# A change to a kernel

A Trainium2 kernel in raw Bass. Each change is traced through the code before it is run; then its result is given, and at the end why.

## The inputs

From the reference program:

~~~python
D_MODEL = 1024
BATCH = 1
SEQ = 256
DEPTH = 1
N_FOX_HEADS = 8
FOX_HEAD_DIM = 64
FOX_WIDTH = N_FOX_HEADS * FOX_HEAD_DIM
N_DIFF_HEADS = 4
DIFF_QK_DIM = 64
DIFF_V_DIM = 2 * DIFF_QK_DIM
DIFF_QK_WIDTH = N_DIFF_HEADS * 2 * DIFF_QK_DIM
DIFF_WIDTH = N_DIFF_HEADS * DIFF_V_DIM
MIX_WIDTH = FOX_WIDTH + DIFF_WIDTH
IN_SIZES = (FOX_WIDTH, FOX_WIDTH, FOX_WIDTH, N_FOX_HEADS,
            DIFF_QK_WIDTH, DIFF_QK_WIDTH, DIFF_WIDTH)
IN_WIDTH = sum(IN_SIZES)
IN_SPLITS = tuple(int(v) for v in np.cumsum(IN_SIZES)[:-1])
ROPE_THETA = 500000.0
ROPE_DIM = DIFF_QK_DIM // 4
D_FF = 2816
FFN_RESIDUAL_WEIGHT = 0.5
Q_BLOCK = 128
RMS_EPS = 1e-6
HG_HEADS = 8
HG_DK = 128
HG_DV = 128
HG_WIDTH = HG_HEADS * HG_DK
HG_CHUNK = 64
AT_HEADS = 8
AT_DH = 128
AT_WIDTH = AT_HEADS * AT_DH
MOBA_BLOCK = 256
MOBA_TOPK = 3
Q_CHUNK = 16
REL_BUCKETS = 32
REL_MAX_DIST = 128
D_FF_2 = -(-8 * D_MODEL // (3 * 256)) * 256
N_BRANCH = 2
NORM_EPS = 1e-6
IN_COLS = sum(IN_SIZES_2)
def setup_inputs(seed=0):
    out = dict(first_inputs(seed))
    for name, value in second_inputs(seed + 1).items():
        if name != "x":
            out[name + "_2"] = value
    return out
def setup_inputs(seed=0):
    import zlib
    import numpy as np
    out = dict(_drawn_inputs(seed))
    spreads = {}
    factors = {'ffn1_post_g': 3.858,
     'mix_post_g': 3.547,
     'fox_forget_b': 8.0,
     'diff_lambda_q1': 8.0,
     'diff_subln_g': 4.626,
     'ffn2_pre_g': 5.476,
     'ffn2_post_g': 7.928,
     'attn_norm_g_2': 5.625,
     'hg_out_norm_g_2': 8.0,
     'q_norm_g_2': 8.0,
     'k_norm_g_2': 8.0,
     'rel_bias_table_2': 5.003,
     'ffn_norm_g_2': 5.363}
    for name, (base, spread) in spreads.items():
        noise = np.random.default_rng([zlib.crc32(name.encode()), seed]).standard_normal(out[name].shape)
        drawn = base * np.exp(spread * noise) if base else spread * noise
        out[name] = __import__('jax').numpy.asarray(drawn.astype(out[name].dtype))
    for name, factor in factors.items():
        out[name] = (out[name] * factor).astype(out[name].dtype)
    return out
~~~

## The kernel

This version passes the check below. Parts that the changes do not touch are left out, as marked.

~~~python
from contextlib import ExitStack
import numpy as np
import concourse.bass as bass
from concourse import mybir
F32 = mybir.dt.float32
F32R = mybir.dt.float32r
BF16 = mybir.dt.bfloat16
U8 = mybir.dt.uint8
ALU = mybir.AluOpType
ACT = mybir.ActivationFunctionType
AX = mybir.AxisListType.X
P = 128
S = 256
TT = S // P
D = 1024
KT = D // P
D_FF = 2816
FC = 256
NC = D_FF // FC
BLK = 512
RING = 3
PIECE = 2048
# ... lines 23 to 27 left out
HG_SCALE = float(128) ** -0.5
# ... lines 29 to 33 left out
FQ, FK, FV, DQ, DK, DV, MIX = (512 * n for n in range(7))
FOX_EVEN, FOX_ODD = 5120, 8192
HQ, HF, HI, HG, AQ, AK, AV, G0, G1 = (1024 * n for n in range(9))
# ... lines 37 to 42 left out
N_WIN2 = N_FFN2 + FFN_PIECES
# ... lines 44 to 51 left out
DIFF_FIRST = [(0, 1), (1, 1), (0, 0), (1, 0)]
FILLS = [DIFF_FIRST if u == T_WOUT else BY_HALF if u in (T_FFN1, T_WOUT2) else BY_TILE for u in range(9)]
# ... lines 54 to 59 stand in the diff
FOX_LEAD = (3, 3)
MOBA_BEHIND, MOBA_LAST = (9, 2, 3), (9, 2, 0)
# ... lines 62 to 65 left out
HALF = 64
# ... lines 67 to 69 left out
G_TURN, G_QG, G_KG, G_GAM, G_END = 0, 72, 73, 74, 90
def constants():
    c = np.zeros((P, C_END), np.float32)
    row, col = np.arange(P)[:, None], np.arange(P)[None, :]
# ... lines 74 to 85 left out
        for i, (at, n) in enumerate(((QX, 3 * m), (QY, 2 * m), (QZ, m))):
# ... lines 87 to 95 left out
def per(ap, m):
    n = ap.shape[1]
    return ap.rearrange("p (k o) -> p k o", o=1).to_broadcast([ap.shape[0], n, m])
def build(nc, x_d, wg_d, wu_d, wd_d, win_d, wout_d, win2_d, whg_d, wat_d, wout2_d,
          fixed_d, rows_d, post_d, rel_d, level_d, hot_d, out_d, row_d, skew_d):
    with ExitStack() as ctx:
        def sb(name, shape, dt=F32):
            return ctx.enter_context(nc.sbuf_tensor(name, shape, dt))
        def sem(name):
            return ctx.enter_context(nc.semaphore(name))
# ... lines 106 to 113 left out
        act_in = sb("act_in", [P, KT, 2, S], F32R)
        act_hi, act_lo = act_in[:, :, 0, :], act_in[:, :, 1, :]
        xs = sb("xs", [P, TT, D])
# ... lines 117 to 119 left out
        with nc.sbuf_tensor("proj_rounded", [P, TT, PROJ], F32R) as proj_rounded:
            pass
        proj = sb("proj", [P, TT, PROJ])
# ... lines 123 to 125 left out
        with nc.sbuf_tensor("hg_attn", [P, 3, 8, P], F32) as attnT:
            pass
        q_sb = sb("att_q", [P, 2, S])
        k_sb = sb("att_k", [P, 2, S])
# ... lines 130 to 133 left out
        idn, cols, rest = fixed[:, 0:P], fixed[:, P:P + G_END], fixed[:, P + G_END:P + G_END + C_END - P]
# ... lines 135 to 144 left out
        lb = sb("lb", [P, 8, 8])
# ... lines 146 to 149 left out
        rstd = sb("rstd", [P, 60])
# ... lines 151 to 153 left out
        acc = ctx.enter_context(nc.psum_tensor("acc", [P, TT, 2, BLK], F32))
        gu = ctx.enter_context(nc.psum_tensor("gu", [P, TT, BLK], F32))
        tp = ctx.enter_context(nc.psum_tensor("tp", [P, 2, BLK], F32))
        def block_banks(g):
            b = g - 6
            if b < 6:
# ... lines 160 to 166 stand in the diff
            return ap.rearrange("p (h n) -> p h n", h=n)
        x_in = [sem(f"x_in{i}") for i in range(2 * TT)]
        part_in = [sem(f"part_in{i}") for i in range(4)]
        tile_turned, tile_hi, tile_lo = sem("tile_turned"), sem("tile_hi"), sem("tile_lo")
        part_hi, part_lo, warm_ready, fixed_in = sem("part_hi"), sem("part_lo"), sem("warm_ready"), sem("fixed_in")
        head_in, bias_parts_in, tail_in = sem("head_in"), sem("bias_parts_in"), sem("tail_in")
        raw_in = [sem(f"raw_in{s}") for s in range(RING)]
        hi_ready, lo_ready, piece_used = sem("hi_ready"), sem("lo_ready"), sem("piece_used")
        row_product, row_copied, row_padded = sem("row_product"), sem("row_copied"), sem("row_padded")
        row_out, rows_spread, bias_in, post_in = sem("row_out"), sem("rows_spread"), sem("bias_in"), sem("post_in")
        dve_setup, act_setup = sem("dve_setup"), sem("act_setup")
        src_ready, turn_full, turn_scaled = sem("src_ready"), sem("turn_full"), sem("turn_scaled")
        act_hi_ready, act_lo_ready = sem("act_hi_ready"), sem("act_lo_ready")
        row_sums, head_squares, head_sums = sem("row_sums"), sem("head_squares"), sem("head_sums")
        rstd_ready, pool_step, dve_step = sem("rstd_ready"), sem("pool_step"), sem("dve_step")
# ... lines 182 to 185 left out
        gate_scaled, sil_scaled, rstd_turned, rstd_row = (
            sem("gate_scaled"), sem("sil_scaled"), sem("rstd_turned"), sem("rstd_row"))
        acc_bank, gu_first, x_half, post_mean = sem("acc_bank"), sem("gu_first"), sem("x_half"), sem("post_mean")
        evac_a, evac_d = sem("evac_a"), sem("evac_d")
        gate_rows, gate_copied = sem("gate_rows"), sem("gate_copied")
        gate_product, gate_abs, gate_log = sem("gate_product"), sem("gate_abs"), sem("gate_log")
        log_f_ready, decay_sum, aug_ready, aug_out, aug_in = (
            sem("log_f_ready"), sem("decay_sum"), sem("aug_ready"), sem("aug_out"), sem("aug_in"))
        lb_in, lb_exp, lam_in, lam_exp = sem("lb_in"), sem("lb_exp"), sem("lam_in"), sem("lam_exp")
        roped, moba_normed = sem("roped"), sem("moba_normed")
        qkT_full, qT_ready, kT_ready = sem("qkT_full"), sem("qT_ready"), sem("kT_ready")
        scores_done, logits_ready = sem("scores_done"), sem("logits_ready")
        max_found, nmax_ready, exp_done = sem("max_found"), sem("nmax_ready"), sem("exp_done")
        rden_ready, ratio_ready, mixed = sem("rden_ready"), sem("ratio_ready"), sem("mixed")
# ... lines 200 to 206 stand in the diff
            sem("hg_y"), sem("hg_y0"), sem("hg_built"), sem("hg_spread"), sem("hg_wide"))
        hg_cross, hg_o, hg_gate, hg_out = sem("hg_cross"), sem("hg_o"), sem("hg_gate"), sem("hg_out")
        merge_gates, merged = sem("merge_gates"), sem("merged")
        out_in, last_part = sem("out_in"), sem("last_part")
# ... lines 211 to 219 left out
        def split_weights(k):
            if k in EXTRA:
                return extra_hi[EXTRA[k]], extra_lo[EXTRA[k]]
            return whi[:, k % RING, :], wlo[:, k % RING, :]
# ... lines 224 to 287 left out
        def rows_joined(banks):
            return banks.rearrange("p two (a m) -> p a two m", m=64)
# ... lines 290 to 299 left out
        def turned_place(u, t, h):
            if u in (T_WHG, T_WOUT2):
                return [heads(proj_rounded[:, t, col + h * BLK:col + (h + 1) * BLK], 4) for col in (HF, HG)]
            return [a[:, 4 * h:4 * h + 4, t * P:(t + 1) * P] for a in (act_hi, act_lo)]
        X_TURNS = [T_FFN1, T_WIN, T_FFN2, T_WIN2, T_FFN3]
        def last_hT(h, t):
# ... lines 306 to 311 stand in the diff
            if u == T_WAT:
                return [place(2 * j + a // 2)[:, a % 2, t * P:(t + 1) * P] for place in (attn_hi, attn_lo)]
# ... lines 314 to 316 left out
        for name in ("pre0", "post0", "pre1", "diff", "post1", "pre2", "post2", "pre3", "moba_q", "moba_k", "hg",
# ... lines 318 to 325 left out
        def norm_n(name, t=0):
            return [(m, a) for m, a, *_ in norms].index((name, t)) + 1
# ... lines 328 to 364 left out
        def _(sp):
# ... lines 366 to 375 left out
            def gate_or_up(w, k, r, c):
                dst = raw[:, k % RING, :].rearrange("p (k n) -> p k n", k=KT)
                load(k, r, [(dst[:, 4 * a:4 * a + 4, :],
                             w.rearrange("(k p) n -> p k n", p=P)[:, 4 * a:4 * a + 4, bass.ds(c * FC, FC)])
                            for a in range(2)])
# ... lines 381 to 421 left out
            def wide(w, k, r, col, j):
                dst = raw[:, k % RING, :].rearrange("p (k n) -> p k n", k=4)
                src = w.rearrange("(k p) n -> p k n", p=P)
                load(k, r, [(dst[:, 2 * a:2 * a + 2, :], src[:, 4 * j + 2 * a:4 * j + 2 * a + 2, bass.ds(col, BLK)])
                            for a in range(2)])
# ... lines 427 to 433 left out
            def post_gain(m):
                if m:
                    sp.wait_ge(x_half, 2 * TT * m)
                else:
                    sp.wait_ge(dve_setup, 1)
                sp.dma_start(post[:, :], post_d[m:m + 1, :].to_broadcast([P, D])).then_inc(post_in, 16)
            ffn(0, N_FFN1)
            post_gain(0)
            for n, group in enumerate(WIN_GROUPS):
                for b in range(3):
                    for j in range(2):
                        wide(win_d, N_WIN + 6 * n + 2 * b + j, 0, group * (3 * BLK + 8) + b * BLK, j)
            post_gain(1)
# ... lines 447 to 453 stand in the diff
            two_blocks(wout2_d, N_WOUT2, BY_J)
            ffn(2, N_FFN3)
            for t in range(TT):
                for b in range(2):
                    for c in range(2 if t and b else 1):
                        sp.wait_ge(x_half, bank_n(4, t, b) + c)
                        at = slice(b * BLK + c * S, b * BLK + (c + 1) * S) if t and b else slice(b * BLK, (b + 1) * BLK)
                        sp.dma_start(out_d[t * P:(t + 1) * P, at], x[:, t, at]).then_inc(out_in, 16)
            sp.wait_ge(out_in, 16 * (2 * TT + 1))
        @block.tensor
        def _(pe):
# ... lines 465 to 470 left out
            def half(k, r, banks, j, t, u=None, tiles=range(4), first_j=0, after_first=None):
                if t == 0 and tiles[0] == 0:
                    pe.wait_ge(lo_ready, k + 1 + 3 * r)
                w_hi, w_lo = (w.rearrange("p (k n) -> p k n", k=4) for w in split_weights(k))
                for a in tiles:
                    hi, lo = stationary(u, t, j, a)
# ... lines 477 to 479 left out
                if t and tiles[-1] == 3:
                    mm.then_inc(piece_used, 1)
                return mm
            def wide(k, r, banks, j):
                half(k, r, banks, j, 0)
                half(k, r, banks, j, 1)
# ... lines 486 to 493 stand in the diff
                    block_half(n0, g0, q // 4, [q % 4])
            def turn_by_rows(banks, a, src):
                for n in range(2):
                    at = slice(64 * n, 64 * n + 64)
                    mm = pe.transpose(banks[:, n, 64 * a:64 * a + 64], src[at, :], idn[at, at])
                return mm
# ... lines 500 to 520 left out
            def first_block():
# ... lines 522 to 533 left out
                def product(j, t, a, rests=None):
                    w_hi, w_lo = (w.rearrange("p (k n) -> p k n", k=4)[:, a, :] for w in split_weights(j))
                    hi, lo = (place[:, a, :] for place in turned_place(u, t, j))
# ... lines 537 to 599 left out
            def ffn(f, n0, u_next):
# ... lines 601 to 617 left out
                def features(k, r, banks):
                    pe.wait_ge(lo_ready if k != n0 + 2 else hi_ready, k + 1 + 3 * r)
                    w_hi, w_lo = (w.rearrange("p (k n) -> p k n", k=KT) for w in split_weights(k))
                    for a in range(2):
                        for i in range(KT):
                            both = act_in[:, i, :, :].rearrange("p a n -> p (a n)")
# ... lines 624 to 631 left out
                def down(k, r, hT, first, t, ends=False):
                    if t == 0:
                        pe.wait_ge(lo_ready, k + 1 + 3 * r)
                    w_hi, w_lo = (w.rearrange("p (k n) -> p k n", k=2) for w in split_weights(k))
# ... lines 636 to 642 left out
                def last_down(k, t):
                    if t == 0:
                        pe.wait_ge(lo_ready, k + 1)
                    w_hi, w_lo = (w.rearrange("p (k n) -> p k n", k=2) for w in split_weights(k))
                    for b in range(2):
# ... lines 648 to 655 left out
                        for a in range(2):
                            mm = three(acc[:, t, b, :], *of_last(a, t), w_hi[:, a, b * BLK:(b + 1) * BLK],
                                       w_lo[:, a, b * BLK:(b + 1) * BLK], start=False, stop=a == 1)
                            if a:
                                mm.then_inc(piece_used if t and b else acc_bank, 1)
# ... lines 661 to 665 left out
                    return tuple(last_hT(h, t)[:, a, :] for h in (act_hi, act_lo))
                features(n0 + 2, 0, tp)
# ... lines 668 to 674 stand in the diff
                with pe.Fori(2, NC - 1) as c:
                    pe.wait_ge(gate_sum, s0 + 2 * (c - 1))
                    features(n0 + 5, c - 2, tp)
# ... lines 678 to 685 left out
                half(k + 1, 0, tp, 1, 0).then_inc(gu_first, 1)
# ... lines 687 to 698 left out
            def turn_qk(p):
                kind, i = pair(p)
                for n in range(2):
                    for h in range(2 if kind == 2 else 1):
                        for t in range(TT):
                            col = ((FQ, FK)[n] + i * P, (DQ, DK)[n] + i * P, (AQ, AK)[n] + i * S + h * P)[kind]
                            mm = pe.transpose(turned[:, n, h * S + t * P:h * S + (t + 1) * P], proj[:, t, col:col + P], idn)
                mm.then_inc(qkT_full, 1)
            def scores(p):
# ... lines 708 to 720 left out
                if kind == 1:
# ... lines 722 to 728 left out
                    both = mask16.rearrange("p (o n) -> p o n", o=1).to_broadcast([P, 2, P])
# ... lines 730 to 744 left out
                if kind == 0:
                    both = mask16.rearrange("p (o n) -> p o n", o=1).to_broadcast([P, 2, P])
# ... lines 747 to 771 left out
            def values(p):
# ... lines 773 to 775 left out
                for h in range(1 if kind == 1 else 2):
                    wid = 64 if kind == 0 else P
                    col = (FV + i * P + 64 * h, DV + i * P, AV + i * S + h * P)[kind]
# ... lines 779 to 792 left out
            def diff_and_fox():
# ... lines 794 to 828 left out
                for p in range(4, 8):
# ... lines 830 to 832 left out
                    if p == 4:
                        pe.wait_ge(evac_a, 6)
                        pe.wait_ge(evac_d, 6)
# ... lines 836 to 843 left out
                    products(FOX_BEHIND[p][1])
            def q_at(t, h):
# ... lines 846 to 861 stand in the diff
                        at = slice(a * HALF, (a + 1) * HALF)
                        mm = pe.matmul(acc[at, t, 0, h * HALF:(h + 1) * HALF], k_at(t, h)[:, at], q_at(t, h)[:, at],
                                       start=True, stop=True)
                mm.then_inc(hg_prod, 1)
            def hg_four(r, t):
                pe.wait_ge(hg_built, TT * r + t + 1)
                pe.wait_ge(hg_spread, TT * r + t + 1)
                pe.wait_ge(hg_k, TT * r + t + 1)
# ... lines 870 to 923 left out
            for f in range(KT):
                both = fgw_split[:, f, :, :].rearrange("p a n -> p (a n)")
# ... lines 926 to 954 left out
            half(N_WOUT + 3, 0, wout_banks(1), 0, 1, tiles=[0], first_j=1)
            turn_x_half(T_FFN2, 0)
            half(N_WOUT + 3, 0, wout_banks(1), 0, 1, tiles=[1], first_j=1)
            turn_x_half(T_FFN2, 1)
            half(N_WOUT + 3, 0, wout_banks(1), 0, 1, tiles=[2, 3], first_j=1)
# ... lines 960 to 978 stand in the diff
                    hg_four(0, 0)
                block_half(N_WIN2, 6, h)
                h += 1
            for r in range(N_RADIX):
# ... lines 983 to 989 stand in the diff
            hg_wide_levels()
            block_half(N_WIN2, 6, h + 1)
            h += 2
            hg_across()
            block_half(N_WIN2, 6, h)
# ... lines 995 to 997 left out
            for h in range(h + 2, MOBA_FIRST):
                block_half(N_WIN2, 6, h)
            pe.wait_ge(hg_out, TT)
            pe.wait_ge(moba_normed, 2)
            attention_between(8, N_WIN2, 6, MOBA_FIRST)
            for t in range(TT):
# ... lines 1004 to 1011 stand in the diff
                    filled(T_WHG, 4)
                for j in range(2):
                    half(N_WHG + j, 0, acc[:, :, 0, :], j, t, T_WHG)
            for j in range(2):
                for t in range(TT):
                    half(N_WHG + 2 + j, 0, acc[:, :, 1, :], j, t, T_WHG)
            pe.wait_ge(o_out, 12)
# ... lines 1019 to 1026 stand in the diff
                        pe.wait_ge(src_ready, 2 * TT + 1)
                        fills(T_WOUT2, from_proj(HI), 0, 1)
                    half(N_WAT + 2 + j, 0, tp, j, t, T_WAT)
# ... lines 1030 to 1049 left out
        def _(act):
            def hi(k, r=0):
                act.wait_ge(raw_in[k % RING], landed(k, r))
                if isinstance(r, int) and k >= RING and k not in EXTRA:
                    act.wait_ge(piece_used, slot_former(k) + 1 + 3 * r)
                elif k >= RING and k not in EXTRA:
                    act.wait_ge(piece_used, k - RING + 1 + 3 * r)
                act.activation(split_weights(k)[0], raw[:, k % RING, :], ACT.Copy).then_inc(hi_ready, 1)
# ... lines 1058 to 1099 left out
            def ffn(f, n0, n1):
# ... lines 1101 to 1113 left out
                def hidden(c, a):
                    act.wait_ge(h_ready, h0 + 2 * c + 1 + a)
                    act.activation(hT_hi[:, a, :], hid[:, a, :], ACT.Copy).then_inc(hT_hi_ready, 1)
                act.wait_ge(rstd_ready, norm_n(f"pre{2 * f}", 0))
# ... lines 1118 to 1120 left out
                act.wait_ge(rstd_ready, norm_n(f"pre{2 * f}", 1))
                edge_silu(n0 + 1, 0, 1)
                hi(n0 + 3)
# ... lines 1124 to 1130 stand in the diff
                hi(n0 + 5)
                silu(1, 0)
                silu(1, 1)
                hi(n0 + 6)
                act.wait_ge(piece_used, n0 + 5)
# ... lines 1136 to 1157 left out
            def evac(g, used, dst):
                act.wait_ge(piece_used, used)
                src = block_banks(g)[:, 0, :]
                act.activation(dst, heads(src, 8) if len(dst.shape) == 3 else src, ACT.Copy, scale=rstd[:, 0:1])\
                   .then_inc(evac_a, 1)
            def block_out(n0, g0, h):
                j = h // 2
                if h % 2 and j % 2:
                    b = j // 2
                    evac(g0 + b, n0 + j + 1, win_place(b, 0) if g0 == 0 else proj[:, 0, b * BLK:(b + 1) * BLK])
# ... lines 1168 to 1170 left out
            def after(n0, g0, h):
                block_out(n0, g0, h)
                next_hi(n0, g0, h)
            def q_out(p):
# ... lines 1175 to 1182 left out
                else:
                    act.activation(q_sb[:, :, :], heads(turned[:, 0, :], 2), ACT.Copy,
                                   scale=cols[:, G_QG:G_QG + 1]).then_inc(qT_ready, 1)
# ... lines 1186 to 1214 left out
            def diff_and_fox():
                def first_out(p):
# ... lines 1217 to 1219 left out
                    act.activation(proj[:, 0, MIX + BLK + p * P:MIX + BLK + (p + 1) * P], o_place(p, 0, 0), ACT.Copy,
                                   scale=rden[:, n + 2:n + 3]).then_inc(o_first, 1)
# ... lines 1222 to 1360 left out
            act.activation(lf[:, 3, :, :], lf[:, 2, :, :], ACT.Exp, scale=-1.0).then_inc(gate_log, 1)
# ... lines 1362 to 1370 left out
            hi(N_FFN2 + 1)
            norms_between(1, T_FFN2, N_FFN2)
# ... lines 1373 to 1398 stand in the diff
                    t = MOBA_Q_SQUARES.index(h)
# ... lines 1400 to 1407 stand in the diff
                if r:
                    act.wait_ge(hg_prod, product_n(r - 1, t))
                m = RADIX[r]
                q = in_blocks(proj[:, t, HQ:HQ + D], m)
                for i, at in ((1, QY), (0, QX), (2, QZ)):
                    n = (3 - i) * m
                    place = hg_queries(t)[:, :, at:at + n * HALF // (4 * m)].rearrange("p h (b n) -> p h b n", n=n)
                    ins = act.activation(place[:, :, :, 0:m], q[:, :, :, (i + 1) * m:(i + 2) * m], ACT.Copy)
                    if i == 1:
# ... lines 1417 to 1433 stand in the diff
            def unpack(t):
                act.wait_ge(hg_copied, product_n(N_RADIX - 1, t))
                for a in range(2):
                    at = slice(a * HALF, (a + 1) * HALF)
                    ins = act.activation(attnT[at, 2 * t, :, at], heads(packed(t)[at, :], 8), ACT.Copy)
# ... lines 1439 to 1441 left out
            for t in range(TT):
                act.activation(attnT[0:HALF, 2 * t, :, HALF:P], heads(acc[t * HALF:(t + 1) * HALF, 0, 0, :], 8), ACT.Copy)\
                   .then_inc(hg_wide, 1)
            unpack(1)
# ... lines 1446 to 1453 stand in the diff
            act.activation(attnT[:, 1, :, :], heads(acc[:, 0, :, :].rearrange("p b n -> p (b n)"), 8), ACT.Copy)\
               .then_inc(hg_cross, 1)
            for t in range(TT):
                act.wait_ge(head_sums, head_n("moba_q", t))
                act.activation(xs[:, t, :], proj[:, t, AK:AK + D], ACT.Square).then_inc(head_squares, 1)
# ... lines 1459 to 1465 left out
            for t in range(TT):
                after(N_WIN2, 6, h + 3 + t)
                act.activation(proj[:, t, HF:HF + D], proj[:, t, HG:HG + D], ACT.Sigmoid).then_inc(hg_gate, 1)
            load_table(2, ACT.Exp)
            for h in range(h + 5, MOBA_FIRST - 1):
                after(N_WIN2, 6, h)
            left = attention_between(8, N_WIN2, 6, MOBA_FIRST)
            for h in left:
                next_hi(N_WIN2, 6, h)
# ... lines 1475 to 1482 stand in the diff
            hi(N_WAT)
            for k in range(4):
# ... lines 1485 to 1496 left out
        def _(pool):
            steps = [0]
            def link(ins):
                steps[0] += 1
                ins.then_inc(pool_step, 1)
                pool.wait_ge(pool_step, steps[0])
            def norm(name, tile=None):
                for m, t, col, n, inv in norms:
                    if m != name or tile not in (None, t):
                        continue
                    if name[:2] == "po":
                        pool.wait_ge(post_mean, TT * int(name[4:]) + t + 1)
                        pool.tensor_tensor(rstd[:, col:col + 1], post_ms[:, t:t + 1], mhalf[:, 0:1], ALU.pow)\
                            .then_inc(rstd_ready, 1)
# ... lines 1511 to 1516 left out
                    pool.tensor_tensor(rstd[:, col:col + n], ms[:, 0:n], mhalf[:, 0:n], ALU.pow).then_inc(rstd_ready, 1)
                    pool.wait_ge(rstd_ready, norm_n(name, t))
            def norms_between(m):
                if m < 3:
                    norm(f"post{m}")
# ... lines 1522 to 1528 stand in the diff
                        pool.tensor_tensor(gate[:, a, :], gate[:, a, :], row, ALU.mult).then_inc(gate_scaled, 1)
                        pool.wait_ge(sil_ready, h0 + 2 * c + 1 + a)
                        pool.tensor_tensor(sil[:, a, :], sil[:, a, :], row, ALU.mult).then_inc(sil_scaled, 1)
            def odd_heads(a, one):
                link(pool.memset(a[1][0:64, :, :], 0.0))
# ... lines 1534 to 1539 left out
            pool.dma_start(rows[:, :], rows_d.to_broadcast([P, R_END])).then_inc(tail_in, 16)
# ... lines 1541 to 1563 left out
            pool.dma_start(bass.AP(tensor=row_d.tensor, offset=0, ap=[[S, 8], [1, S]]), decay_rows).then_inc(aug_out, 16)
            pool.wait_ge(aug_out, 16)
            for a, r in ((fox_q, 0), (fox_k, 1)):
                for h, at in ((0, 64), (1, 0)):
                    pool.dma_start(a[h][at + r:at + r + 1, :, :], bass.AP(tensor=row_d.tensor, offset=h * S, ap=[[8 * S, 1], [2 * S, 4], [1, S]]))                        .then_inc(aug_in, 16)
            norm("diff")
# ... lines 1570 to 1581 stand in the diff
                    whole = block_decay(r + 1, t).rearrange("p (b o) -> p b o", o=1)
                    link(pool.tensor_tensor(end[:, :, 1:2], f[:, :, 2:3], f[:, :, 3:4], ALU.mult))
                    link(pool.tensor_tensor(end[:, :, 0:1], f[:, :, 1:2], end[:, :, 1:2], ALU.mult))
                    ins = pool.tensor_tensor(whole, f[:, :, 0:1], end[:, :, 0:1], ALU.mult)
# ... lines 1586 to 1591 stand in the diff
                v = heads(proj[:, t, AK:AK + D], 8)
                ins = pool.tensor_tensor(v, v, per(rstd[:, 42 + 8 * t:50 + 8 * t], P), ALU.mult)
# ... lines 1594 to 1604 left out
        def _(dve):
            steps = [0]
            def link(ins):
                steps[0] += 1
                ins.then_inc(dve_step, 1)
                dve.wait_ge(dve_step, steps[0])
            def lo(k, r=0):
                dve.wait_ge(hi_ready, k + 1 + 3 * r)
                w_hi, w_lo = split_weights(k)
                dve.tensor_tensor(w_lo, raw[:, k % RING, :], w_hi.bitcast(F32), ALU.subtract).then_inc(lo_ready, 1)
            def half_lo(k, b):
                dve.wait_ge(hi_ready, k + 1)
                w_hi, w_lo = (w[:, b * PIECE // 2:(b + 1) * PIECE // 2] for w in split_weights(k))
                ins = dve.tensor_tensor(w_lo, raw[:, k % RING, b * PIECE // 2:(b + 1) * PIECE // 2], w_hi.bitcast(F32),
# ... lines 1619 to 1758 left out
            def evac(g, used, dst):
                dve.wait_ge(piece_used, used)
                src = block_banks(g)[:, 1, :]
                dve.tensor_scalar(dst, heads(src, 8) if len(dst.shape) == 3 else src, rstd[:, 1:2], None, ALU.mult)\
                   .then_inc(evac_d, 1)
            def block_out(n0, g0, h):
                j = h // 2
                if h % 2 and j % 2:
                    b = j // 2
                    evac(g0 + b, n0 + j + 1, win_place(b, 1) if g0 == 0 else proj[:, 1, b * BLK:(b + 1) * BLK])
            def next_lo(n0, g0, h):
                j = h // 2
                if h % 2:
                    lo(n0 + j + RING)
            def after(n0, g0, h):
                block_out(n0, g0, h)
                next_lo(n0, g0, h)
# ... lines 1776 to 1860 left out
            def output(p):
# ... lines 1862 to 1871 left out
                for t in range(1 if kind == 1 else 0, TT):
                    for h in range(1 if kind == 1 else 2):
                        r = rden[:, n + (0 if t else 2) + h:n + (0 if t else 2) + h + 1]
                        col = (MIX + i * P + 64 * h, MIX + BLK + i * P, AQ + i * S + h * P)[kind]
# ... lines 1876 to 1951 left out
            def attention_between(p0, n0, g0, h0, also=lambda p: None):
# ... lines 1953 to 1955 left out
                put_off = [h0 - 1]
                for p in range(p0, p0 + 4):
# ... lines 1958 to 1964 left out
                    put_off = here[0] + here[1]
# ... lines 1966 to 1983 left out
            def first_lo(j, a, n):
# ... lines 1985 to 1989 left out
                w_hi, w_lo = split_weights(j)
                dve.tensor_tensor(w_lo[:, cut], raw[:, j, cut], w_hi[:, cut].bitcast(F32), ALU.subtract)\
                   .then_inc(lo_ready if a + n == 4 else part_lo, 1)
            def first_rest(i, *tiles):
                for a in tiles:
# ... lines 1995 to 1999 left out
                    ins = dve.scalar_tensor_tensor(out=rest, in0=first_bank(i, a), scalar=first_gain(i, a),
# ... lines 2001 to 2050 left out
            for t in range(TT):
                ins = dve.scalar_tensor_tensor(out=lf[:, 2, t, :], in0=tp[:, 0, 16 * t + 8:16 * t + 16],
                                               scalar=rstd[:, t:t + 1], in1=rows[:, R_FB:R_FB + 8], op0=ALU.mult, op1=ALU.add)
            link(ins)
            for t in range(TT):
                ins = dve.scalar_tensor_tensor(out=lf[:, 1, t, :], in0=tp[:, 0, 16 * t:16 * t + 8],
# ... lines 2057 to 2071 left out
            for h in range(4, 11):
                after(N_WIN, 0, h)
                if h == 9:
                    dve.wait_ge(decay_sum, 1)
                    dve.tensor_copy(decay_rows, tp[0:8, 1, 0:S]).then_inc(aug_ready, 1)
            diff_and_fox()
            fills(T_WOUT, 2, 3)
            lo(N_WOUT + 3)
            lo(N_FFN2)
            norms_between(1, T_FFN2, N_FFN2)
# ... lines 2082 to 2104 stand in the diff
                f = block_decay(r, t).rearrange("p (h b four) -> p h b four", h=16, four=4)
                return f[:, :, :, i:i + 1].to_broadcast([P, 16, HALF // (4 * RADIX[r]), n])
            def build_second(r, t):
                m = RADIX[r]
                dve.wait_ge(hg_q, TT * r + t + 1)
                if r:
                    dve.wait_ge(hg_prod, product_n(r - 1, t))
                    dve.wait_ge(hg_tot, t + 1)
# ... lines 2113 to 2153 left out
            def keep_four(r, t):
# ... lines 2155 to 2158 left out
                for i, at in enumerate((QX, QY, QZ)):
                    wide = (3 - i) * HALF // 4
# ... lines 2161 to 2166 left out
            def square_sums(name, t):
                dve.wait_ge(head_squares, head_n(name, t) - head_n("diff", 3))
                at = {"moba_q": 26, "moba_k": 42, "hg": 10}[name] + 8 * t
                dve.tensor_reduce(sums[:, at:at + 8], heads(xs[:, t, :], 8), AX, ALU.add).then_inc(head_sums, 1)
            def along(h):
                after(N_WIN2, 6, h)
                if h in MOBA_Q_SQUARES:
# ... lines 2174 to 2206 stand in the diff
                along(h)
                h += 1
            for t in range(TT):
                square_sums("moba_k", t)
            after(N_WIN2, 6, h)
            for t in range(TT):
                dve.wait_ge(rstd_ready, norm_n("moba_q", t))
                v = heads(proj[:, t, AQ:AQ + D], 8)
                ins = dve.tensor_tensor(v, v, per(rstd[:, 26 + 8 * t:34 + 8 * t], P), ALU.mult)
# ... lines 2216 to 2282 left out
def kernel(**inputs):
# ... lines 2284 to 2292 left out
        return np.repeat(of(name, P, 1), times, axis=1)
# ... lines 2294 to 2324 left out
    row = nc.dram_tensor("bias_rows", (8, TOEP), F32, kind="Internal").ap()
# ... lines 2326 to 2331 left out
~~~

## The check

Each version is built for the chip and then run in the instruction-level simulator with its race detector on. The run must end, and the outputs must be finite and agree with the reference within bounds. A version can fail by a data race, a semaphore race, a deadlock, NaN or inf, wrong values, a read of memory that it has not written, or a refusal by the build. The simulator fills memory that was never written with NaN and refuses most reads of bytes that still belong to an earlier tile.

## Change 1, to the kernel above

~~~diff
--- before.py
+++ after.py
@@ -54,6 +54,8 @@
 C_ID, C_TRI, C_ONES, C_MASK, C_COS, C_SIN, C_SAME = 0, 128, 256, 384, 512, 528, 544
 C_END = 608
 HG_FIRST, HG_LEAD, MOBA_FIRST = 24, 2, 56
+HG_STEPS = (4, 3, 3)
+HG_PIECES = 8
 MOBA_Q_SQUARES = [44, 48]
 WIN_GROUPS = [1, 0]
 DIFF_FROM, DIFF_LEAD, DIFF_BEHIND = 12, (4, 2), (6, 1, 2)
@@ -160,7 +162,13 @@
                 return [gu, acc[:, 0, :, :], acc[:, 1, :, :], acc[:, 0, :, :], tp, acc[:, 0, :, :]][g] if b < 0 else \
                     [gu, acc[:, 0, :, :], acc[:, 1, :, :]][b % 3]
             return [gu, tp][b % 2] if b < 14 else [acc[:, 0, :, :], tp][b % 2]
-        FORMER = {3: 1, 5: 3, 9: 6, 10: 7, 11: 8, 12: 9, 14: 12, 15: 13, 16: 14, 17: 15, 18: 16, 19: 17, 21: 19, 22: 20, 23: 21}
+        def evac_n(g):
+            return g + 1 - (4 if g > 7 else 0)
+        def head_banks(n):
+            return [acc[:, 1, :, :], gu, acc[:, 0, :, :], acc[:, 1, :, :], gu, acc[:, 0, :, :], acc[:, 1, :, :], tp][n]
+        def head_places(tile, at, i):
+            return tile[:, :, at + i * P:at + (i + 1) * P]
+        FORMER = {3: 1, 5: 3, 14: 12, 15: 13, 16: 14, 17: 15, 18: 16, 19: 17, 21: 19, 22: 20, 23: 21}
         def right_of(ap, m):
             return ap.rearrange("p (b two m) -> p b two m", two=2, m=m)[:, :, 1, :]
         def heads(ap, n):
@@ -200,7 +208,8 @@
         late_exp, late_rden, o_first = sem("late_exp"), sem("late_rden"), sem("o_first")
         attn_hi_ready, hg_kept = sem("attn_hi_ready"), sem("hg_kept")
         pT_full, pT_a, pT_d, pv_done, o_out = sem("pT_full"), sem("pT_a"), sem("pT_d"), sem("pv_done"), sem("o_out")
-        hg_zeros, hg_sig, hg_turned, hg_f, hg_q0 = sem("hg_zeros"), sem("hg_sig"), sem("hg_turned"), sem("hg_f"), sem("hg_q0")
+        hg_zeros, hg_sig, hg_f, hg_q0 = sem("hg_zeros"), sem("hg_sig"), sem("hg_f"), sem("hg_q0")
+        head_full, head_sum, head_scaled = sem("head_full"), sem("head_sum"), sem("head_scaled")
         hg_q, hg_k, hg_tot, hg_prod, hg_copied = (
             sem("hg_q"), sem("hg_k"), sem("hg_tot"), sem("hg_prod"), sem("hg_copied"))
         hg_y, hg_y0, hg_built, hg_spread, hg_wide = (
@@ -306,6 +315,9 @@
             return h[:, 2 * t:2 * t + 2, P:2 * P]
         gate, row = tmp[:, 0, :].rearrange("p (a n) -> p a n", a=2), tmp[:, 1, 0:S]
         turned_rstd, turned_hid = acc[:, 1, 0, 0:S], acc[:, 1, 1, :].rearrange("p (a n) -> p a n", a=2)
+        head_sums_at, head_row = k_sb, q_sb[:, 0, :]
+        def rstd_rows(f):
+            return f + 1 if f < 2 else f + 2
         def turn_n(u):
             return 4 * u - (4 if u > T_WAT else 0)
         def stationary(u, t, j, a):
@@ -447,7 +459,12 @@
             two_blocks(wout_d, N_WOUT, [(0, 1), (1, 1), (0, 0), (1, 0)])
             ffn(1, N_FFN2)
             post_gain(2)
-            with sp.Fori(0, 6) as i:
+            for b in range(2):
+                for j in range(2):
+                    wide(win2_d, N_WIN2 + 2 * b + j, 0, HI + b * BLK, j)
+            for n in range(HG_PIECES):
+                gate_or_up(win2_d, N_WIN2 + 4 + n, 0, (HF if n < 4 else HQ) // FC + n % 4)
+            with sp.Fori(2, 6) as i:
                 three_blocks(win2_d, N_WIN2, i, 3 * BLK)
             two_blocks(whg_d, N_WHG, BY_B)
             two_blocks(wat_d, N_WAT, BY_B)
@@ -486,8 +503,10 @@
             def block_half(n0, g0, h, tiles=range(4)):
                 g = g0 + h // 4
                 if h % 4 == 0 and tiles[0] == 0 and g in FORMER:
-                    pe.wait_ge(evac_a, FORMER[g] + 1)
-                    pe.wait_ge(evac_d, FORMER[g] + 1)
+                    pe.wait_ge(evac_a, evac_n(FORMER[g]))
+                    pe.wait_ge(evac_d, evac_n(FORMER[g]))
+                if h % 4 == 0 and tiles[0] == 0 and g in (12, 13):
+                    pe.wait_ge(head_sum, 10 if g == 12 else 16)
                 half(n0 + h // 2, 0, block_banks(g), h // 2 % 2, h % 2, tiles=tiles)
             def tiles_of(n0, g0, qs):
                 for q in qs:
@@ -668,7 +687,7 @@
                 turn_rstd()
                 turn_hidden()
                 features(n0 + 3, 0, gu)
-                pe.wait_ge(rstd_row, f + 1)
+                pe.wait_ge(rstd_row, rstd_rows(f))
                 pe.wait_ge(hT_lo_ready, t0 + 1)
                 for t in range(TT):
                     down(n0 + 4, 0, of_step, True, t)
@@ -846,16 +865,33 @@
                 return proj[:, t, HQ + h * P:HQ + (h + 1) * P]
             def k_at(t, h):
                 return proj[:, t, HF + h * P:HF + (h + 1) * P]
-            def hg_turn(t):
-                if t:
-                    pe.wait_ge(hg_sig, t)
-                    pe.wait_ge(hg_q0, t)
-                for n, col in enumerate((HF, HQ)):
-                    for h in range(8):
-                        mm = turn_by_rows(acc[:, n, :, :], h, proj[:, t, col + h * P:col + (h + 1) * P])
-                    mm.then_inc(hg_turned, 1)
+            def turn_head_rstd():
+                pe.wait_ge(rstd_ready, norm_n("pre3", 1))
+                for t in range(TT):
+                    mm = pe.transpose(tp[:, 0, t * P:(t + 1) * P], rstd[:, t:t + 1].to_broadcast([P, P]), idn)
+                mm.then_inc(rstd_turned, 1)
+            def two_heads(n):
+                k, banks = N_WIN2 + 4 + n, head_banks(n)
+                if n in (1, 2):
+                    pe.wait_ge(evac_a, evac_n(5 + n))
+                    pe.wait_ge(evac_d, evac_n(5 + n))
+                elif n == 7:
+                    pe.wait_ge(rstd_row, 3)
+                elif n:
+                    pe.wait_ge(head_sum, 2 * n - 4)
+                pe.wait_ge(lo_ready, k + 1)
+                w_hi, w_lo = (w.rearrange("p (k n) -> p k n", k=KT) for w in split_weights(k))
+                for a in range(2):
+                    for i in range(KT):
+                        both = act_in[:, i, :, :].rearrange("p a n -> p (a n)")
+                        pe.matmul(banks[:, a, :], w_hi[:, i, a * P:(a + 1) * P], both, start=i == 0, stop=False)
+                for a in range(2):
+                    for i in range(KT):
+                        mm = pe.matmul(banks[:, a, 0:S], w_lo[:, i, a * P:(a + 1) * P], act_in[:, i, 0, :],
+                                       start=False, stop=i == KT - 1)
+                    mm.then_inc(piece_used if a else head_full, 1)
             def hg_diagonal(t):
-                pe.wait_ge(hg_q0, TT)
+                pe.wait_ge(hg_q0, 8)
                 pe.wait_ge(hg_k, t + 1)
                 for h in range(8):
                     for a in range(2):
@@ -960,19 +996,15 @@
             start_block(T_FFN2, N_FFN2, gu)
             ffn(1, N_FFN2, T_WIN2)
             start_block(T_WIN2, N_WIN2, block_banks(6))
-            for h in range(4, HG_FIRST):
+            for h in range(4, 8):
                 block_half(N_WIN2, 6, h)
+            turn_head_rstd()
+            for n in range(HG_PIECES):
+                two_heads(n)
             h = HG_FIRST
             for _ in range(HG_LEAD):
                 block_half(N_WIN2, 6, h)
                 h += 1
-            pe.wait_ge(evac_a, 12)
-            pe.wait_ge(evac_d, 12)
-            for t in range(TT):
-                hg_turn(t)
-                for _ in range(3):
-                    block_half(N_WIN2, 6, h)
-                    h += 1
             for t in range(TT):
                 hg_diagonal(t)
                 if t:
@@ -983,7 +1015,7 @@
                 for t in range(TT):
                     if r or t:
                         hg_four(r, t)
-                    for _ in range(3 if r == 0 else 2):
+                    for _ in range(HG_STEPS[r]):
                         block_half(N_WIN2, 6, h)
                         h += 1
             block_half(N_WIN2, 6, h)
@@ -1004,8 +1036,8 @@
                 pe.wait_ge(src_ready, TT + t + 1)
                 fills(T_WHG, from_proj(HQ), 2 * t, 2 * t + 1)
                 block_half(N_WIN2, 6, 70 + t, range(0 if t else 1, 4))
-            pe.wait_ge(evac_a, 23)
-            pe.wait_ge(evac_d, 23)
+            pe.wait_ge(evac_a, evac_n(22))
+            pe.wait_ge(evac_d, evac_n(22))
             filled(T_WHG, 2)
             for t in range(TT):
                 if t:
@@ -1019,8 +1051,8 @@
             for j in range(2):
                 for t in range(TT):
                     half(N_WAT + j, 0, gu, j, t, T_WAT)
-            pe.wait_ge(evac_a, 24)
-            pe.wait_ge(evac_d, 24)
+            pe.wait_ge(evac_a, evac_n(23))
+            pe.wait_ge(evac_d, evac_n(23))
             for j in range(2):
                 for t in range(TT):
                     if j and not t:
@@ -1124,7 +1156,7 @@
                 hi(n0 + 4)
                 if f == 0:
                     first_setup()
-                act.wait_ge(rstd_turned, f + 1)
+                act.wait_ge(rstd_turned, rstd_rows(f))
                 act.activation(row, turned_rstd, ACT.Copy).then_inc(rstd_row, 1)
                 act.wait_ge(hT_full, 3 * f + 1)
                 act.activation(hT_hi[:, :, :], turned_hid, ACT.Copy).then_inc(hT_hi_ready, 1)
@@ -1373,26 +1405,22 @@
             ffn(1, N_FFN2, N_WIN2)
             norms_between(2, T_WIN2, N_WIN2)
             act.wait_ge(rstd_ready, norm_n("pre3", 0))
-            with act.Fori(0, 2) as i:
-                for b in range(3):
-                    hi(N_WIN2 + 3 + 2 * b, 2 * i)
-                    evac(6 + b, N_WIN2 + 2 + 2 * b + 6 * i, proj[:, 0, bass.ds(b * BLK + i * (3 * BLK), BLK)])
-                    hi(N_WIN2 + 4 + 2 * b, 2 * i)
-            h = HG_FIRST
-            for t in range(TT):
-                z, q = (rows_joined(acc[:, n, :, :]) for n in range(2))
-                f_to, k_to, q_to = (a.rearrange("p (h two m) -> p h two m", two=2, m=64)
-                                    for a in (xs[:, t, :], proj[:, t, HF:HF + D], proj[:, t, HQ:HQ + D]))
-                act.wait_ge(hg_turned, 2 * t + 1)
-                act.activation(f_to, z, ACT.Sigmoid)
-                act.activation(k_to, z, ACT.Sigmoid, scale=-1.0).then_inc(hg_sig, 1)
-                act.wait_ge(hg_turned, 2 * t + 2)
-                act.activation(q_to, q, ACT.Copy, scale=HG_SCALE).then_inc(hg_q0, 1)
-                after(N_WIN2, 6, HG_FIRST + 1 + 4 * t)
-                if t == 0:
-                    after(N_WIN2, 6, HG_FIRST + 3)
-            after(N_WIN2, 6, HG_FIRST + 7)
-            h = HG_FIRST + 8
+            for b in range(2):
+                hi(N_WIN2 + 3 + 2 * b)
+                evac(6 + b, N_WIN2 + 2 + 2 * b, proj[:, 0, HI + b * BLK:HI + (b + 1) * BLK])
+                hi(N_WIN2 + 4 + 2 * b)
+            act.wait_ge(rstd_turned, 3)
+            act.activation(head_row, tp[:, 0, 0:S], ACT.Copy).then_inc(rstd_row, 1)
+            for n in range(HG_PIECES):
+                hi(N_WIN2 + 7 + n)
+                if n < 4:
+                    for i in (2 * n, 2 * n + 1):
+                        z = heads(head_sums_at[:, i % 2, :], 2)
+                        act.wait_ge(head_scaled, i + 1)
+                        act.activation(head_places(xs, 0, i), z, ACT.Sigmoid)
+                        act.activation(head_places(proj, HF, i), z, ACT.Sigmoid, scale=-1.0).then_inc(hg_sig, 1)
+            after(N_WIN2, 6, HG_FIRST + 1)
+            h = HG_FIRST + HG_LEAD
             def along(h):
                 after(N_WIN2, 6, h)
                 if h in MOBA_Q_SQUARES:
@@ -1400,8 +1428,8 @@
                     act.wait_ge(hg_k, 2 * TT)
                     act.wait_ge(hg_q, 2 * TT)
                     act.wait_ge(hg_tot, TT)
-                    act.wait_ge(evac_a, 16)
-                    act.wait_ge(evac_d, 16)
+                    act.wait_ge(evac_a, evac_n(15))
+                    act.wait_ge(evac_d, evac_n(15))
                     act.activation(xs[:, t, :], proj[:, t, AQ:AQ + D], ACT.Square).then_inc(head_squares, 1)
             def spread(r, t):
                 act.wait_ge(hg_q, TT * r + t + 1)
@@ -1417,17 +1445,14 @@
                         ins.then_inc(hg_y0, 1)
                 ins.then_inc(hg_spread, 1)
             for t in range(TT):
+                spread(0, t)
                 along(h)
                 h += 1
-                spread(0, t)
             for r in range(N_RADIX):
                 for t in range(TT):
-                    for hh in range(2):
-                        along(h)
-                        h += 1
                     if r < N_RADIX - 1:
                         spread(r + 1, t)
-                    if r == 0:
+                    for _ in range(HG_STEPS[r]):
                         along(h)
                         h += 1
             n = HG_BANK_USES + 1
@@ -1446,8 +1471,8 @@
             along(h)
             along(h + 1)
             h += 2
-            act.wait_ge(evac_a, 18)
-            act.wait_ge(evac_d, 18)
+            act.wait_ge(evac_a, evac_n(17))
+            act.wait_ge(evac_d, evac_n(17))
             act.wait_ge(hg_wide, TT)
             act.wait_ge(hg_kept, TT)
             act.wait_ge(hg_prod, n + 1)
@@ -1475,8 +1500,8 @@
             fills(T_WHG, 0, 1)
             fills(T_WHG, 2, 3)
             after(N_WIN2, 6, 71)
-            act.wait_ge(evac_d, 24)
-            act.wait_ge(evac_a, 24)
+            act.wait_ge(evac_d, evac_n(23))
+            act.wait_ge(evac_a, evac_n(23))
             for t in range(TT):
                 act.activation(proj[:, t, G0:G0 + 2 * D], proj[:, t, G0:G0 + 2 * D], ACT.Sigmoid).then_inc(merge_gates, 1)
             hi(N_WHG + 3)
@@ -1522,7 +1547,7 @@
                 norm(f"pre{m + 1}")
             def ffn(f):
                 h0, s0 = 2 * f * NC, 2 * f * (NC - 2)
-                pool.wait_ge(rstd_row, f + 1)
+                pool.wait_ge(rstd_row, rstd_rows(f))
                 with pool.Fori(1, NC - 1) as c:
                     for a in range(2):
                         pool.wait_ge(gate_sum, s0 + 2 * c - 1 + a)
@@ -1570,12 +1595,13 @@
             norms_between(1)
             ffn(1)
             norms_between(2)
-            pool.wait_ge(hg_turned, 1)
+            pool.wait_ge(rstd_row, 3)
+            for i in range(8):
+                z = head_sums_at[:, i % 2, :]
+                pool.wait_ge(head_sum, i + 1)
+                pool.tensor_tensor(z, z, head_row, ALU.mult).then_inc(head_scaled, 1)
+            pool.wait_ge(hg_f, 8)
             for t in range(TT):
-                pool.memset(attnT[HALF:P, 2 * t, :, 0:HALF], 0.0).then_inc(hg_zeros, 1)
-            pool.wait_ge(hg_zeros, TT)
-            for t in range(TT):
-                pool.wait_ge(hg_f, t + 1)
                 for r in range(N_RADIX):
                     f = block_decay(r, t).rearrange("p (b four) -> p b four", four=4)
                     end = to_block_end(r, t).rearrange("p (b two) -> p b two", two=2)
@@ -1586,6 +1612,11 @@
                     if r < N_RADIX - 1:
                         link(ins)
                 ins.then_inc(hg_tot, 1)
+            pool.wait_ge(hg_q0, 8)
+            pool.wait_ge(hg_tot, TT)
+            for t in range(TT):
+                pool.memset(attnT[HALF:P, 2 * t, :, 0:HALF], 0.0).then_inc(hg_zeros, 1)
+            pool.wait_ge(hg_zeros, TT)
             norm("moba_q")
             norm("moba_k")
             for t in range(TT):
@@ -2082,23 +2113,46 @@
             ffn(1, N_FFN2, N_WIN2)
             norms_between(2, T_WIN2, N_WIN2)
             dve.wait_ge(rstd_ready, norm_n("pre3", 1))
-            with dve.Fori(0, 2) as i:
-                for b in range(3):
-                    lo(N_WIN2 + 3 + 2 * b, 2 * i)
-                    evac(6 + b, N_WIN2 + 2 + 2 * b + 6 * i, proj[:, 1, bass.ds(b * BLK + i * (3 * BLK), BLK)])
-                    lo(N_WIN2 + 4 + 2 * b, 2 * i)
-            for t in range(TT):
-                dve.wait_ge(hg_sig, t + 1)
-                f, k = heads(xs[:, t, :], 8), heads(proj[:, t, HF:HF + D], 8)
-                link(dve.tensor_tensor(f, f, per(lb[:, 7, :], P), ALU.mult))
-                dve.tensor_tensor(f, f, per(lb[:, 6, :], P), ALU.add).then_inc(hg_f, 1)
-                dve.tensor_tensor(k, k, per(lb[:, 7, :], P), ALU.mult).then_inc(hg_k, 1)
-                dve.wait_ge(hg_f, t + 1)
-                after(N_WIN2, 6, HG_FIRST + 1 + 4 * t)
-                if t == 0:
-                    after(N_WIN2, 6, HG_FIRST + 3)
-            block_out(N_WIN2, 6, HG_FIRST + 7)
-            h = HG_FIRST + 8
+            for b in range(2):
+                lo(N_WIN2 + 3 + 2 * b)
+                evac(6 + b, N_WIN2 + 2 + 2 * b, proj[:, 1, HI + b * BLK:HI + (b + 1) * BLK])
+                lo(N_WIN2 + 4 + 2 * b)
+            def summed(i):
+                n, a = i // 2, i % 2
+                if a:
+                    dve.wait_ge(piece_used, N_WIN2 + 5 + n)
+                else:
+                    dve.wait_ge(head_full, n + 1)
+                if 2 <= i < 10:
+                    dve.wait_ge(hg_sig, i - 1)
+                elif i >= 10:
+                    dve.wait_ge(hg_q0, i - 9)
+                dve.tensor_reduce(head_sums_at[:, a, :], head_banks(n)[:, a, :].rearrange("p (two n) -> p n two", two=2), AX, ALU.add)\
+                   .then_inc(head_sum, 1)
+            def gates(i):
+                f, k = head_places(xs, 0, i), head_places(proj, HF, i)
+                dve.wait_ge(hg_sig, i + 1)
+                dve.tensor_scalar(f, f, lb[:, 7, i:i + 1], lb[:, 6, i:i + 1], ALU.mult, ALU.add).then_inc(hg_f, 1)
+                ins = dve.tensor_scalar(k, k, lb[:, 7, i:i + 1], None, ALU.mult)
+                if i == 7:
+                    ins.then_inc(hg_k, TT)
+            def query(i):
+                dve.wait_ge(head_sum, 9 + i)
+                dve.scalar_tensor_tensor(out=head_places(proj, HQ, i), in0=heads(head_sums_at[:, i % 2, :], 2), scalar=HG_SCALE,
+                                         in1=heads(head_row, 2), op0=ALU.mult, op1=ALU.mult).then_inc(hg_q0, 1)
+            for n in range(HG_PIECES):
+                if n == 4:
+                    dve.wait_ge(rstd_row, 3)
+                for i in (2 * n, 2 * n + 1):
+                    summed(i)
+                    if n >= 4:
+                        query(i - 8)
+                if 1 <= n <= 4:
+                    gates(2 * n - 2)
+                    gates(2 * n - 1)
+                lo(N_WIN2 + 7 + n)
+            after(N_WIN2, 6, HG_FIRST + 1)
+            h = HG_FIRST + HG_LEAD
             def of_q(r, t, at, n):
                 return hg_queries(t)[:, :, at:at + n * HALF // 4].rearrange("p h (b n) -> p h b n", n=n * RADIX[r])
             def decays(r, t, i, n):
@@ -2174,33 +2228,26 @@
                     square_sums("moba_q", MOBA_Q_SQUARES.index(h))
             for t in range(TT):
                 dve.wait_ge(hg_prod, t + 1)
-                dve.wait_ge(hg_q0, TT)
+                dve.wait_ge(hg_q0, 8)
+                dve.wait_ge(hg_f, 8)
                 q = proj[:, t, HQ:HQ + D]
                 dve.tensor_tensor(q, q, xs[:, t, :], ALU.mult).then_inc(hg_q, 1)
                 build_second(0, t)
                 keep_diagonal(t)
                 build_first(0, t)
-                if t == 0:
-                    next_lo(N_WIN2, 6, HG_FIRST + 7)
                 along(h)
                 h += 1
-            put_off = []
             for r in range(N_RADIX):
                 for t in range(TT):
                     keep_four(r, t)
-                    if put_off:
-                        along(put_off.pop())
-                    along(h)
                     decay_queries(r, t)
                     if r < N_RADIX - 1:
                         build_second(r + 1, t)
                     decay_keys(r, t)
                     if r < N_RADIX - 1:
                         build_first(r + 1, t)
-                    along(h + 1)
-                    h += 2
-                    if r == 0:
-                        put_off.append(h)
+                    for _ in range(HG_STEPS[r]):
+                        along(h)
                         h += 1
             decay_across()
             for t in range(TT):
~~~

### Trace

1. Hunks in order.
- Constants: `HG_STEPS`, `HG_PIECES` are added.
- Helpers: `evac_n`, `head_banks`, `head_places`; `FORMER` loses 9 to 12. `hg_turned` becomes `head_full`, `head_sum`, `head_scaled`.
- Aliases: `head_sums_at` is `k_sb`, `head_row` is row 0 of `q_sb`; `rstd_rows` renumbers `rstd_row` and `rstd_turned`.
- SP: HI as four wide pieces, HF and HQ as eight 256-column pieces, then `Fori(2, 6)`.
- PE: `hg_turn` goes; `turn_head_rstd` (tp) and `two_heads` (acc, gu, tp) come; evac waits are renumbered.
- ACT: the two-trip loop is unrolled and sigmoids go per head; `along` and `spread` are regrouped.
- Pool: row scaling of `head_sums_at`; the attnT memset moves behind `hg_tot`.
- DVE: `summed`, `gates`, `query`; regrouped `along`.

2. Do pieces and columns still meet? The old loop read 3*BLK columns per trip, so two trips were 12 pieces covering HQ, HF, HI. The new start is 2*2 + 8 = 12 pieces. The loop at i=2 starts at column 2*1536 = 3072 = HG. Piece n<4 takes column (1024//256 + n)*256, that is HF + 256n; n=4 gives column 0, which is HQ. Each helper issues two DMAs per piece, so `raw_in` grows as before. The slot is 8*256 = 2048 = PIECE. This agrees.

3. Are the evacuation counts right? Blocks 6 and 7 make 7 and 8; block 12 is the ninth: `evac_n(12)` = 13-4 = 9. Block 23 gives 20. The printed waits 16, 18, 23, 24 become `evac_n` of 15, 17, 22, 23, or 12, 14, 19, 20. A left-out line with an old constant cannot be checked here.

The removed `pe.wait_ge(evac_a, 12)` also ordered HI for PE. `two_heads(2)` waits for `evac_n(7)` = 8 on both engines, which covers both HI blocks.

4. PSUM banks of `two_heads`. n=0 takes acc[:,1], which old block 8 also entered with no FORMER entry, after the same FFN. Is it free on its own merit? The matmuls consume act_in made from the x that this FFN's accumulators fed, and the start block already used all eight K tiles. n=1 takes gu after evac 7, n=2 acc[:,0] after evac 8. n=3 waits head_sum 2 (heads 0,1 of n=0), n=4 waits 4, n=5 waits 6, n=6 waits 8. n=7 takes tp after rstd_row 3, when ACT has read tp. Block 12 (gu) waits 10, which is both heads of n=4; block 13 (tp) waits 16. `hg_diagonal` enters acc after `hg_q0` 8, and the eighth query follows `summed(15)`. No bank is shared between engines at once: DVE reads bank a=0 after `head_full`, while PE then writes only bank a=1.

5. Values. `both` is hi then lo, 512 columns, one bank. The product is feature by token, with w_lo times act_hi added to columns 0:S. `start` clears each bank once, at i==0 for its own a; the later groups have `start=False`. The reduce over "p (two n) -> p n two" adds the halves into [P, 256]. `heads(z, 2)` is [P, 2, 128], the token tiles, and `head_places` is [P, TT, 128] at head i. The old result was feature, head, token in `xs[:, t, :]`, the same layout. The scale: transposing `rstd[:, t]` broadcast gives rstd of the token along columns on each partition, as the old per-token evac scale did. The gate f*lb7+lb6 takes `lb[:, 7, i:i+1]`, the value `per` broadcast before. Both pointer scalars are F32, so they share a dtype, as the Trainium skill asks of two in one instruction.

6. The two slots of `head_sums_at`. i=2: waits hg_sig 1, head 0's two sigmoids. i=8: hg_sig 7, head 6. i=9: hg_sig 8. i=10: hg_q0 1, `query(0)`. i=15: hg_q0 6, `query(5)`, which read i=13's slot. Pool's in-place write at i waits head_sum i+1, ACT waits head_scaled i+1. `query(i)` waits its own head_sum 9+i, and `rstd_row` 3 precedes n=4. Closed.

7. Could the eight rounds lock? ACT round n: hi(7+n) waits piece 4+n; sigmoids need head_scaled 2n+2, hence DVE sums of round n, which need hg_sig 2n from ACT round n-1. DVE's lo(7+n) needs hi(7+n), issued before those sigmoids. PE n=3 needs lo(7) from DVE round 0; n=7 needs lo(11) from round 4. There is no cycle. rstd_row: FFNs 0 and 1 give 1, 2; the new row gives 3; FFN 2 waits 4.

8. Step counts. PE: 24+2 = 26, two diagonals to 28, then 8+6+6 to 48. The old count also reached 48. ACT and DVE run the same numbers. Tests:
- PE block 27 follows hg_four(0,0), needing spread(0,0) and the first build; ACT issues spread(0,0) before along(26), DVE builds before along(26).
- Block 34 needs lo 17, made in DVE along(29) after keep_four(0,0), whose product is done. DVE along(31) needs piece 15, which PE finishes before hg_four(0,1).
- hg_four(1,0) follows block 35 and needs spread(1,0), issued by ACT before along(28).
- At 42, lo 21 came in along(37). At 44, block 17 needs evac 15 from along(39); ACT's squares wait hg_k 4 and evac_n(15), both past.
All advance.

9. `hg_k` is raised once by TT = 2. The Trainium skill lists compute semaphores as stepping by 1. Does a step of 2 fail? Every reader is a `wait_ge`, and the value 2 equals the old two steps; whether the builder refuses it is not shown, so some risk stays.

10. attnT is declared and released immediately before `q_sb` and `k_sb`, so they probably lie under it. The moved memset waits `hg_q0` 8, after the last read of `head_row` and the sums by DVE; Pool's own reads precede hg_sig and hg_f. That closes the overwrite. Do the zeros still reach their reader in order? Formerly Pool waited `hg_zeros` ahead of `hg_tot`; now a reader needs `hg_zeros` itself or the later moba norms. The reading lines are left out, so this stays open.

11. `xs` and proj HF are written by ACT only after head_scaled, hence after PE finished the earlier turns. `pool.wait_ge(hg_f, 8)` and DVE's waits on 8 close the reads of f.

12. Weighing: no printed line shows a fault. The riskiest access is the `query` read of `q_sb`/`k_sb` beneath attnT, closed by `pool.wait_ge(hg_q0, 8)`. Open remain the reader of the zeros and the step of 2. A pass is forecast; the next likeliest result is a data race on attnT.

Verdict before the run: it passes the check (chance of passing: 69 in 100).

### Result

The version passed the check.

## Why change 1 passed

A near version read memory that it had not written, or went out of bounds:

~~~text
RuntimeError: Attempt to read data for sbuf tensor att_k (id: 27) accessed memory that's potentially conflicting with
  - hg_attn (line 128, 
~~~

From that version to this one:

~~~diff
--- before.py
+++ after.py
@@ -1601,7 +1601,4 @@
                 pool.wait_ge(head_sum, i + 1)
                 pool.tensor_tensor(z, z, head_row, ALU.mult).then_inc(head_scaled, 1)
-            for t in range(TT):
-                pool.memset(attnT[HALF:P, 2 * t, :, 0:HALF], 0.0).then_inc(hg_zeros, 1)
-            pool.wait_ge(hg_zeros, TT)
             pool.wait_ge(hg_f, 8)
             for t in range(TT):
@@ -1616,4 +1613,9 @@
                         link(ins)
                 ins.then_inc(hg_tot, 1)
+            pool.wait_ge(hg_q0, 8)
+            pool.wait_ge(hg_tot, TT)
+            for t in range(TT):
+                pool.memset(attnT[HALF:P, 2 * t, :, 0:HALF], 0.0).then_inc(hg_zeros, 1)
+            pool.wait_ge(hg_zeros, TT)
             norm("moba_q")
             norm("moba_k")
~~~

The place most likely to break is shared memory. `head_sums_at` is `k_sb` (tensor `att_k`), and the message reports that a read of `att_k` conflicts with `hg_attn`, the tensor behind `attnT`. Pool zeroes part of `attnT` while the head sums still use `att_k`.

Pool's scaling loop covers only heads 0 to 7, the gates. The queries, sums 8 to 15, follow in the same two slots: `summed(i)` writes them and `query` reads `head_sums_at[:, i % 2, :]`.

In the near version the memset stood right after that loop and ahead of `pool.wait_ge(hg_f, 8)`, so nothing made it wait for the queries, nor for ACT's sigmoids of heads 6 and 7, which read the slots after `head_scaled`. The refused read may be either; the message names the tensors, not the instruction. Waiting for `hg_f` 8 first would cover the sigmoids but not the queries: `gates(7)` is issued in round 4, before sums 10 to 15.

Here the memset stands behind `pool.wait_ge(hg_q0, 8)`, raised by the eighth query. All eight queries have then read their slots. ACT's reads come before `hg_sig`, on which `gates` waits before raising `hg_f`, and Pool has waited for `hg_f` 8.

The new wait closes no cycle in the printed lines: the queries need `head_sum` and `rstd_row`, neither raised by the memset. The deciding rule, that the simulator refuses most reads of bytes another tensor has taken over, comes from the check and the message.

The trace in hindsight. Step 10 decided it: the overlay of `attnT`, closed by `pool.wait_ge(hg_q0, 8)`. The recounts hold: slots and waits in step 6, blocks 26 to 48 in step 8, `evac_n` in step 3. Step 10's "probably lie under it" was a guess; the message confirms it for `att_k`, and the part of it shown names no `att_q`. Step 4's free `acc[:, 1]`, step 7's "waits piece 4+n" and step 11's "earlier turns" rested on left-out lines. The pass settles, for build and simulator, the `hg_k` increment of TT and the order of the zeros against their reader; on a chip neither was run.

To carry over. When a change borrows idle buffers as scratch, list every tensor laid over them and check that the first write to each waits for the last scratch reader, including later rounds on other engines, not just the writing engine's own loop.
